# A change to a kernel

A Trainium2 kernel in raw Bass. Each change is traced through the code before it is run; then its result is given, and at the end why.

## The inputs

From the reference program:

~~~python
D_MODEL = 2048
BATCH = 1
SEQ = 256
DEPTH = 1
F32 = jnp.float32
CHUNK = 64
N_META = 16
N_MIXERS = 3
CONV_WIDTH = 31
MLA_HEADS = D_MODEL // 128
MLA_Q_LORA = D_MODEL // 4
MLA_KV_LORA = D_MODEL // 8
MLA_NOPE = 128
MLA_ROPE = 64
MLA_V = 128
ROPE_THETA = 10000.0
Q_BLOCK = 128
HGRN_HEAD_DIM = 128
HGRN_HEADS = D_MODEL // HGRN_HEAD_DIM
HGRN_BLOCK = 16
N_EXPERTS = 32
N_GROUPS = 4
EXPERTS_PER_GROUP = N_EXPERTS // N_GROUPS
TOP_K = 2
EXPERT_FF = D_MODEL // 4
MOE_BLOCK = 256
DEEPNORM_ALPHA = (2 * DEPTH) ** 0.25
DEEPNORM_BETA = (8 * DEPTH) ** -0.25
N_CONV_LAYERS = len(range(0, DEPTH, N_MIXERS))
N_MLA_LAYERS = len(range(1, DEPTH, N_MIXERS))
N_HGRN_LAYERS = len(range(2, DEPTH, N_MIXERS))
LN_EPS = 1e-5
RMS_EPS = 1e-6
kernel_name = 'hybrid_chunk_causal_conv_mla_hgrn2_moe'
~~~

The reference program's inputs, by name, type and shape:

~~~text
x: float32 [1, 256, 2048]
meta_tokens: float32 [16, 2048]
ln_mix_g: float32 [1, 2048]
ln_mix_b: float32 [1, 2048]
ln_ffn_g: float32 [1, 2048]
ln_ffn_b: float32 [1, 2048]
conv_pw1_w: float32 [1, 2048, 4096]
conv_pw1_b: float32 [1, 4096]
conv_dw_w: float32 [1, 31, 2048]
conv_dw_b: float32 [1, 2048]
conv_ln_g: float32 [1, 2048]
conv_ln_b: float32 [1, 2048]
conv_pw2_w: float32 [1, 2048, 2048]
conv_pw2_b: float32 [1, 2048]
mla_wdq: float32 [0, 2048, 512]
mla_q_norm_g: float32 [0, 512]
mla_wuq: float32 [0, 512, 3072]
mla_wdkv: float32 [0, 2048, 320]
mla_kv_norm_g: float32 [0, 256]
mla_wukv: float32 [0, 256, 4096]
mla_wo: float32 [0, 2048, 2048]
hgrn_w_in: float32 [0, 2048, 8192]
hgrn_lb_logits: float32 [1, 2048]
hgrn_norm_g: float32 [0, 128]
hgrn_wo: float32 [0, 2048, 2048]
router_w: float32 [2048, 32]
router_b: float32 [32]
moe_w_gate: float32 [1, 32, 2048, 512]
moe_w_up: float32 [1, 32, 2048, 512]
moe_w_down: float32 [1, 32, 512, 2048]
~~~

## The kernel

This version passes the check below. Parts that the changes do not touch are left out, as marked.

~~~python
import concourse.bass as bass
from concourse import mybir
from concourse.bass import ds
from contextlib import ExitStack
D = 2048
SEQ = 256
META = 16
LEN = META + SEQ
TAPS = 31
E = 32
GROUPS = 4
PER = E // GROUPS
FF = 512
P = 128
KT = D // P
TT = SEQ // P
SLOTS = 64
BLOCKS = SEQ // SLOTS
ALPHA = 2.0 ** 0.25
LN_EPS = 1e-5
PAD = TAPS - 1 - META
PAR = 5 + TAPS
RING = 12
RAW = 4
PARTS = 4
W1_CHUNKS = 2 * KT
W_CHUNKS = W1_CHUNKS + KT
QUAD = 4
QUADS = E // QUAD
LOOKUPS = BLOCKS + 1
PW2_LEAD = 2
N_CONSTS = 9
ACT_TAPS = 5
POOL_SUMS = 3
DVE_TAPS = TAPS - ACT_TAPS
TERMS = 17
PAIR_OF = (0, 1, 2, 1)
TILE_OPS = 1 + DVE_TAPS + 2
TAP_OPS = 4 * TILE_OPS
def build(nc, xT_in, x_in, par_in, w1, w2, b2, ln1_g, ln1_b, ln2_g, ln2_b, rw_in, rb_in, wg, wu, wd, out):
    f32, bf16, u32, i32 = mybir.dt.float32, mybir.dt.bfloat16, mybir.dt.uint32, mybir.dt.int32
    f32r = mybir.dt.float32r
    ALU, ACT, AX = mybir.AluOpType, mybir.ActivationFunctionType, mybir.AxisListType
    ctx = ExitStack()
    with ctx:
        def sb(name, shape, dt=f32):
            return ctx.enter_context(nc.sbuf_tensor(name, shape, dt))
        def sem(name):
            return ctx.enter_context(nc.semaphore(name))
        def under(name, shape):
            with nc.sbuf_tensor(name, shape, f32r) as tensor:
                return tensor
        ring_r = under("ring_r", [P, RING, 2048])
        ring = sb("ring", [P, RING, 2048])
        xT_r = under("xT_r", [P, KT, LEN])
        x_lo = xT_r[:, :, :]
        s_hi = xT_r[:, :, 0:SEQ]
        xT = sb("xT", [P, KT, LEN])
# ... lines 59 to 62 left out
        x_hi = under("x_hi", [P, KT, LEN])
# ... lines 64 to 78 left out
        before = sb("before", [P, P], bf16)
# ... lines 80 to 117 left out
        def by_k(t, g):
            return h[:, t, g * 1024:(g + 1) * 1024].rearrange("p (n c) -> p c n", c=8)
        xgT = gain_bias[:, :, :].rearrange("p a (k i s) -> p (a k) i s", i=QUAD, s=SLOTS)
        expert_sb = xT[:, :, :].rearrange("p k t -> p (k t)")
        y = expert_sb[:, 0:D]
        act_sb, mid = expert_sb[:, D:D + 256], expert_sb[:, D + 256:D + 512]
        midT = expert_sb[:, D + 512:D + 768].rearrange("p (c s) -> p c s", c=2)
        result = ring[:, 0:TT, :]
        ps = ctx.enter_context(nc.psum_tensor("ps", [P, 8, 512], f32))
        taps_a, taps_b = ps[:, 6, 0:SEQ], ps[:, 6, SEQ:2 * SEQ]
        ps_mean, ps_var = ps[:, 7, 0:SEQ], ps[:, 6, 0:SEQ]
        ps_gu, ps_mid, ps_pT = ps[:, 0, :], ps[:, 1, 0:256], ps[:, 1, 256:512]
        ps_y, ps_x, ps_add = ps[:, 2:4, :], ps[:, 4:6, :], ps[:, 6:8, :]
        arrived = [sem(f"arrived{s}") for s in range(RING)]
        freed = [sem(f"freed{s}") for s in range(RING)]
        xT_in_s = [sem("xT_lo"), sem("xT_hi")]
        par_s, x_s, b2_s, gain_s, bias_s, rw_s, rb_s = (
            sem(n) for n in ("par_in", "x_in", "b2_in", "gain_in", "bias_in", "rw_in", "rb_in"))
        consts = sem("consts")
        marks = sem("marks")
        x_hi_s, x_lo_s = sem("x_hi_s"), sem("x_lo_s")
        w_hi = sem("w_hi")
        w_lo = sem("w_lo")
        w_used = sem("w_used")
        primed = sem("primed")
        s_hi_s, s_lo_s = sem("s_hi_s"), sem("s_lo_s")
        glu_s = sem("glu_s")
        taps = sem("taps")
        pool_terms = sem("pool_terms")
        pooled = sem("pooled")
        sums = sem("sums")
        centred = sem("centred")
        squared = sem("squared")
        var_in = sem("var_in")
        root = sem("root")
        var_ready = sem("var_ready")
        root_made = sem("root_made")
        pool_steps = sem("pool_steps")
        scaled = sem("scaled")
        silu_c = sem("silu_c")
        pw2 = sem("pw2")
# ... lines 159 to 177 left out
        add_ps = sem("add_ps")
        added = sem("added")
        act_done = sem("act_done")
        mid_done = sem("mid_done")
        midT_ps = sem("midT_ps")
        midT_sb = sem("midT_sb")
        y_sb = [sem("y_sb_act"), sem("y_sb_dve")]
        all_added = sem("all_added")
        total_0 = sem("total_0")
        gain2_s, bias2_s = sem("gain2_in"), sem("bias2_in")
        out_ready = sem("out_ready")
        out_s = sem("out_s")
        block = ctx.enter_context(nc.Block())
        def wait(eng, s, value):
            if isinstance(value, int) and value <= 0:
                return
            eng.wait_ge(s, value)
        w1_v = w1.rearrange("(k p) n -> p k n", p=P)
        def raw_slot(n):
            return n % RAW
        def hi_slot(n):
            return RAW + 2 * (n % PARTS)
        def lo_slot(n):
            return RAW + 2 * (n % PARTS) + 1
        wg_v = wg.rearrange("e (g p c) n -> e g p (c n)", g=2, c=8)
        wu_v = wu.rearrange("e (g p c) n -> e g p (c n)", g=2, c=8)
        wd_v = wd.rearrange("e (f p) n -> e f p n", p=P)
        CHUNKS = []
        for g in range(2):
            for c0 in (0, 4):
                CHUNKS += [("gate", g, c0), ("up", g, c0)]
        CHUNKS += [("down", f, 0) for f in range(4)]
        def slot_of(j):
            return j % RING
        def landed_before(s):
            return W_CHUNKS // RAW if s < RAW else 0
        def chunk_used(eng, j, items):
            if not (isinstance(items, int) and items <= 0):
                eng.wait_ge(freed[slot_of(j)], items)
        def signal_of(j):
            return slot_of(j + 1 if CHUNKS[j][0] == "gate" else j)
        def n_is_first(n):
            return isinstance(n, int) and n == 0
        UP_END, DOWN_END = 7, 11
        def expert_of(m):
            return m % E
        def block_of(m):
            return m // E
        def load_quads(eng):
            eng.wait_ge(pairs_s, 1)
            return eng.value_load(quads_i[0:1, 0:1], min_val=QUADS, max_val=BLOCKS * QUADS)
        def load_last_pair(eng):
            return eng.value_load(quads_i[0:1, 1:2], min_val=2 * QUADS - 1, max_val=2 * BLOCKS * QUADS - 1)
        @block.sync
        def _(sp):
            def pw1_chunks(i, xT_v=None):
                for c in range(8):
                    col = (c % 2) * D + (4 * i + c // 2) * P
                    wait(sp, w_lo, 8 * i + c - RAW + 1)
                    sp.dma_start(ring[:, raw_slot(c), :].rearrange("p (k n) -> p k n", k=KT),
                                 w1_v[:, :, ds(col, P)]).then_inc(arrived[raw_slot(c)], 16)
                    if xT_v is not None and c == 0:
                        sp.dma_start(xT[:, 8:16, :], xT_v[:, 8:16, :]).then_inc(xT_in_s[1], 16)
                        sp.dma_start(par[:, :], par_in).then_inc(par_s, 16)
            def pw2_chunk(k):
                n = W1_CHUNKS + k
                sp.wait_ge(w_lo, n - RAW + 1)
                sp.dma_start(ring[:, raw_slot(n), :], w2[k * P:(k + 1) * P, :]).then_inc(arrived[raw_slot(n)], 16)
            xT_v = xT_in.rearrange("(k p) t -> p k t", p=P)
            sp.dma_start(xT[:, 0:8, :], xT_v[:, 0:8, :]).then_inc(xT_in_s[0], 16)
            pw1_chunks(0, xT_v)
            sp.dma_start(b2_row, b2).then_inc(b2_s, 16)
            with sp.Fori(1, KT // 4) as i:
                pw1_chunks(i)
            for k in range(RAW):
                pw2_chunk(k)
            sp.wait_ge(w_used, W1_CHUNKS)
            sp.dma_start(h[:, :, :], x_in.rearrange("(t p) d -> p t d", p=P)).then_inc(x_s, 16)
            sp.dma_start(gain, ln1_g.broadcast_to([P, D])).then_inc(gain_s, 16)
            sp.dma_start(rw[:, :], rw_in).then_inc(rw_s, 16)
            sp.dma_start(rb[:, :], rb_in.broadcast_to([P, E])).then_inc(rb_s, 16)
            for k in range(RAW, KT):
                pw2_chunk(k)
                if k == RAW + 3:
                    sp.wait_ge(primed, 1)
                    sp.dma_start(bias, ln1_b.broadcast_to([P, D])).then_inc(bias_s, 16)
            def expert_chunks(n):
                e = expert_of(n)
                for j, (kind, a, c0) in enumerate(CHUNKS):
                    s = slot_of(j)
                    if n_is_first(n) and s < RAW:
                        sp.wait_ge(w_lo, W_CHUNKS - RAW + s + 1)
                    elif n_is_first(n):
                        sp.wait_ge(w_used, W_CHUNKS - PARTS + (s - RAW) // 2 + 1)
                    else:
                        sp.wait_ge(freed[signal_of(j)], n)
                    if kind == "down":
                        src = wd_v[ds(e, 1), a, :, :].rearrange("o p n -> (o p) n")
                    else:
                        src = (wg_v if kind == "gate" else wu_v)[ds(e, 1), a, :, c0 * FF:(c0 + 4) * FF]\
                            .rearrange("o p n -> (o p) n")
                    sp.dma_start(ring[:, s, :], src).then_inc(arrived[s], 16)
            def quad(i):
                for q in range(QUAD):
                    expert_chunks(QUAD * i + q)
            quad(0)
            quads = load_quads(sp)
            with sp.Fori(1, QUADS) as i:
                quad(i)
            with sp.If(quads > QUADS):
# ... lines 288 to 301 left out
        def _(pool):
            n_marks = [0]
            def mark(ins):
                n_marks[0] += 1
                ins.then_inc(marks, 1)
                pool.wait_ge(marks, n_marks[0])
            def const(ins):
                ins.then_inc(consts, 1)
# ... lines 310 to 325 left out
            const(nc.gpsimd.iota(slot_no[:, :, :], [[SLOTS, LOOKUPS], [1, SLOTS]], base=0,
                                 channel_multiplier=0, **fl))
            def low(n, c):
                pool.wait_ge(w_hi, n + 1)
                nc.gpsimd.tensor_tensor(ring_r[:, lo_slot(c), :], ring[:, raw_slot(c), :],
                                        ring_r[:, hi_slot(c), :].bitcast(f32), ALU.subtract).then_inc(w_lo, 1)
            def pool_sum(tile):
                steps = (POOL_SUMS - 1) * tile
                pool.wait_ge(pool_terms, tile + 1)
                nc.gpsimd.tensor_tensor(terms[:, 0:2, :], terms[:, 0:2, :], terms[:, 2:4, :], ALU.add
                                        ).then_inc(pool_steps, 1)
                pool.wait_ge(pool_steps, steps + 1)
                nc.gpsimd.tensor_tensor(terms[:, 0, :], terms[:, 0, :], terms[:, 1, :], ALU.add
                                        ).then_inc(pool_steps, 1)
                pool.wait_ge(pool_steps, steps + 2)
                nc.gpsimd.tensor_tensor(terms[:, 0, :], terms[:, 0, :], terms[:, 4, :], ALU.add).then_inc(pooled, 1)
            def low_pass(i):
                for j in range(4):
                    low(8 * i + 2 * j + PARTS, 2 * j % 4)
                    low(8 * i + 2 * j + 1 + PARTS, (2 * j + 1) % 4)
                    pool_sum(4 * i + j)
            def inverse_root(count, dst, var):
                pool.wait_ge(var_ready, count)
                nc.gpsimd.tensor_tensor(dst, var, minus_half[:, 0:1], ALU.pow).then_inc(root_made, 1)
            for n in range(PARTS):
                low(n, n)
            with pool.Fori(0, KT // 4) as i:
                low_pass(i)
            for n in range(W1_CHUNKS + PARTS, W_CHUNKS):
                low(n, n % 4)
            for norm in range(2):
                for t in range(TT):
                    inverse_root(1 + norm * TT + t, rstd[:, t:t + 1], mv[:, t, 1:2])
                if norm == 0:
                    pool.wait_ge(h_hi_0, 2)
                    pool.wait_ge(w_used, W_CHUNKS)
                    for g in range(2):
                        part = slice(8 * g, 8 * g + 8)
                        nc.gpsimd.tensor_tensor(h_lo[:, 0, part, :], by_k(0, g), h_hi[:, 0, part, :].bitcast(f32),
                                                ALU.subtract).then_inc(h_lo_0, 1)
        @block.scalar
        def _(act):
            def preload(func):
                act.preload_act_table(func)
            def high(n, c):
                act.wait_ge(arrived[raw_slot(c)], 16 * (n - c) // RAW + 16 * (c // RAW) + 16)
                wait(act, w_used, n - PARTS + 1)
                nc.scalar.activation(ring_r[:, hi_slot(c), :], ring[:, raw_slot(c), :], ACT.Copy
                                     ).then_inc(w_hi, 1)
            preload(ACT.Sigmoid)
            for half in range(2):
                act.wait_ge(xT_in_s[half], 16)
                nc.scalar.activation(x_hi[:, 8 * half:8 * half + 8, :], xT[:, 8 * half:8 * half + 8, :], ACT.Copy
                                     ).then_inc(x_hi_s, 1)
                high(half, half)
            for n in range(2, PARTS):
                high(n, n)
            act.wait_ge(par_s, 16)
            def gates_of(i):
                for j in range(4):
                    high(8 * i + 2 * j + PARTS, 2 * j + PARTS)
                    act.wait_ge(w_used, 8 * i + 2 * j + 2)
                    if j < 2:
                        wait(act, taps, (i - 1) * TAP_OPS + (j + 2) * TILE_OPS + 1)
                    else:
                        act.wait_ge(taps, i * TAP_OPS + (j - 2) * TILE_OPS + 1)
                    nc.scalar.activation(glu_sig[:, j % 2, :], ps[:, 2 * PAIR_OF[j] + 1, 0:LEN], ACT.Sigmoid,
                                         bias=par[:, ds((4 * i + j) * PAR + 1, 1)]).then_inc(glu_s, 1)
                    high(8 * i + 2 * j + 1 + PARTS, 2 * j + 1 + PARTS)
                    act.wait_ge(taps, i * TAP_OPS + j * TILE_OPS + 1)
                    for m in range(ACT_TAPS):
                        k = DVE_TAPS + m
                        ins = nc.scalar.activation(terms[:, m, :], u[:, j % 2, k:k + SEQ], ACT.Copy,
# ... lines 399 to 411 left out
            for k in range(KT):
                act.wait_ge(scaled, k // 4 + 1)
                nc.scalar.activation(conv[:, k, :], conv[:, k, :], ACT.Silu,
                                     scale=par[:, k * PAR + 3:k * PAR + 4],
                                     bias=par[:, k * PAR + 4:k * PAR + 5]).then_inc(silu_c, 1)
            for n in range(W1_CHUNKS + PARTS, W_CHUNKS):
                high(n, n)
            for n in range(4):
                t, half = n // 2, n % 2
                if n == 2:
                    for g in range(2):
                        nc.scalar.activation(h_hi[:, 0, 8 * g:8 * g + 8, :], by_k(0, g), ACT.Copy).then_inc(h_hi_0, 1)
                    act.wait_ge(logits, 1)
                    nc.scalar.activation(logit_parts[:, 0:P], ps[:, 0, 0:P], ACT.Copy).then_inc(logit_sb, 1)
                act.wait_ge(hT_ps, n + 1)
                nc.scalar.activation(hT[:, 8 * half:8 * half + 8, t * P:(t + 1) * P],
# ... lines 428 to 434 left out
            def copy_x(i):
                chunk_used(act, UP_END, QUAD * i)
                for b in range(8):
                    act.wait_ge(x_ps, 8 * i + b + 1)
                    nc.scalar.activation(xgT[:, 2 * b:2 * b + 2, :, :], ps_x[:, b % 2, :].rearrange(
                        "p (k i s) -> p k i s", k=2, s=SLOTS), ACT.Copy).then_inc(x_sb, 1)
            def quad(i):
                for q in range(QUAD):
                    n = QUAD * i + q
                    chunk_used(act, UP_END, n + 1)
                    wait(act, mid_done, n)
                    nc.scalar.activation(act_sb, ps_gu[:, 0:256], ACT.Silu).then_inc(act_done, 1)
                    if q == QUAD - 1:
                        copy_x(i + 1)
                    chunk_used(act, DOWN_END, n + 1)
                    wait(act, add_ps, 8 * (2 * i + q // 2))
                    half = slice(q % 2 * SLOTS, (q % 2 + 1) * SLOTS)
                    nc.scalar.activation(y[half, 0:1024], ps_y[0:SLOTS, :, :].rearrange("p b n -> p (b n)"), ACT.Copy
                                         ).then_inc(y_sb[0], 1)
            copy_x(0)
# ... lines 455 to 461 left out
        def _(dve):
            n_step, n_root = [0], [0]
            def done(ins):
                n_step[0] += 1
                ins.then_inc(step, 1)
                dve.wait_ge(step, n_step[0])
            def inverse_root(root, var, tmp):
                n_root[0] += 1
                dve.wait_ge(root_made, n_root[0])
                refine(root, var, tmp)
            def refine(root, var, tmp):
                done(nc.vector.tensor_tensor(tmp, root, root, ALU.mult))
                done(nc.vector.tensor_tensor(tmp, tmp, var, ALU.mult))
                done(nc.vector.tensor_scalar(tmp, tmp, -0.5, 1.5, ALU.mult, ALU.add))
                done(nc.vector.tensor_tensor(root, root, tmp, ALU.mult))
            done(nc.vector.memset(u[:, :, 0:PAD], 0.0))
            for half in range(2):
                dve.wait_ge(x_hi_s, half + 1)
                part = slice(8 * half, 8 * half + 8)
                nc.vector.tensor_tensor(x_lo[:, part, :], xT[:, part, :], x_hi[:, part, :].bitcast(f32),
                                        ALU.subtract).then_inc(x_lo_s, 1)
            dve.wait_ge(par_s, 16)
            def conv_pass(i):
                for j in range(4):
                    at = (4 * i + j) * PAR
                    count = (4 * i + j) * TILE_OPS
                    wait(dve, taps, count)
                    dve.wait_ge(glu_s, 4 * i + j + 1)
                    nc.vector.scalar_tensor_tensor(
                        out=u[:, j % 2, PAD:PAD + LEN], in0=ps[:, 2 * PAIR_OF[j], 0:LEN],
                        scalar=par[:, at:at + 1], in1=glu_sig[:, j % 2, :],
                        op0=ALU.add, op1=ALU.mult).then_inc(taps, 1)
                    dve.wait_ge(taps, count + 1)
                    for k in range(DVE_TAPS):
                        tap = par[:, at + 5 + k:at + 6 + k]
                        src, dst = u[:, j % 2, k:k + SEQ], (taps_a, taps_b)[k % 2]
                        if k == 0:
                            ins = nc.vector.tensor_scalar(dst, src, tap, par[:, at + 2:at + 3],
                                                          ALU.mult, ALU.add)
                        elif k == 1:
                            ins = nc.vector.tensor_scalar(dst, src, tap, None, ALU.mult)
                        else:
                            dve.wait_ge(taps, count + k)
                            ins = nc.vector.scalar_tensor_tensor(out=dst, in0=src, scalar=tap, in1=dst,
                                                                 op0=ALU.mult, op1=ALU.add)
                        ins.then_inc(taps, 1)
                    tile = conv[:, 4 * i + j, :]
                    dve.wait_ge(pooled, 4 * i + j + 1)
                    dve.wait_ge(taps, count + 1 + DVE_TAPS)
                    nc.vector.tensor_tensor(tile, taps_a, terms[:, 0, :], ALU.add).then_inc(taps, 1)
                    dve.wait_ge(taps, count + 2 + DVE_TAPS)
                    nc.vector.tensor_tensor(tile, taps_b, tile, ALU.add).then_inc(taps, 1)
# ... lines 514 to 517 left out
            for c in range(4):
                part = conv[:, 4 * c:4 * c + 4, :]
                nc.vector.tensor_tensor(part, part, mean_sb.rearrange("p (o t) -> p o t", o=1)
                                        .broadcast_to([P, 4, SEQ]), ALU.subtract).then_inc(centred, 1)
            dve.wait_ge(sums, 2)
            nc.vector.tensor_scalar(var_c, ps_var, LN_EPS, None, ALU.add).then_inc(var_in, 1)
            dve.wait_ge(root, 1)
            done(nc.vector.reciprocal(rstd_c, rstd_c))
            refine(rstd_c, var_c, newton)
            def split_tiles(c):
                dve.wait_ge(silu_c, 4 * c + 4)
                part = slice(4 * c, 4 * c + 4)
                nc.vector.tensor_copy(s_hi[:, part, :], conv[:, part, :]).then_inc(s_hi_s, 1)
                dve.wait_ge(s_hi_s, c + 1)
                nc.vector.tensor_tensor(s_lo[:, part, :], conv[:, part, :], s_hi[:, part, :].bitcast(f32),
                                        ALU.subtract).then_inc(s_lo_s, 1)
            for c in range(4):
                part = conv[:, 4 * c:4 * c + 4, :]
# ... lines 536 to 539 left out
            split_tiles(3)
            def norm_stats(t, src, bank_done=None):
                for c in range(4):
                    if bank_done:
                        bank_done(c)
                    ins = nc.vector.bn_stats(stats[:, t, c, :], src[:, c])
                done(ins)
                done(nc.vector.bn_aggr(mv[:, t, :], stats[:, t, :, :].rearrange("p c s -> p (c s)")))
                nc.vector.tensor_scalar(mv[:, t, 1:2], mv[:, t, 1:2], LN_EPS, None, ALU.add).then_inc(var_ready, 1)
                inverse_root(rstd[:, t:t + 1], mv[:, t, 1:2], norm_tmp)
            def norm_apply(t, ready, src, scaled_by_gain, dst):
                first = []
                for c in range(5):
                    if c < 4:
                        nc.vector.scalar_tensor_tensor(out=scaled_by_gain[:, c, :], in0=src[:, c, :],
                                                       scalar=mv[:, t, 0:1], in1=gain[:, c * 512:(c + 1) * 512],
                                                       op0=ALU.subtract, op1=ALU.mult).then_inc(step, 1)
                        n_step[0] += 1
                        first.append(n_step[0])
                    if c > 0:
                        cols = slice((c - 1) * 512, c * 512)
                        dve.wait_ge(step, first[c - 1])
                        nc.vector.scalar_tensor_tensor(out=dst[:, cols], in0=scaled_by_gain[:, c - 1, :],
                                                       scalar=rstd[:, t:t + 1], in1=bias[:, cols],
                                                       op0=ALU.mult, op1=ALU.add).then_inc(ready, 1)
            dve.wait_ge(gain_s, 16)
            dve.wait_ge(bias_s, 16)
            for t in range(TT):
                def bank_done(c):
                    if 4 * t + c < 7:
                        dve.wait_ge(pw2, 4 * t + c + 1)
                    else:
                        dve.wait_ge(w_used, W_CHUNKS)
                norm_stats(t, ps[:, 4 * t:4 * t + 4, :], bank_done)
                banks = ps[:, 4 * t:4 * t + 4, :]
# ... lines 575 to 583 left out
            dve.wait_ge(logits, 2)
            nc.vector.tensor_copy(logit_parts[:, P:2 * P], ps[:, 1, 0:P]).then_inc(logit_sb, 1)
            dve.wait_ge(logits_T, 1)
            nc.vector.tensor_reduce(score[:, :, :], ps[:, 2, 0:SEQ].rearrange("p (t g e) -> p t e g", t=TT, g=4),
# ... lines 588 to 630 left out
            def pick_slots(i):
                wait(dve, x_ps, 8 * i)
                wait(dve, weighted, i)
                nc.vector.tensor_tensor(
                    pick[:, :, :, :],
                    slot_no[:, ds(block_of(QUAD * i), 1), :].rearrange("p (o i) s -> p o i s", o=1)
                    .broadcast_to([P, TT, QUAD, SLOTS]),
                    rank[:, :, ds(expert_of(QUAD * i), QUAD)].rearrange("p t (i o) -> p t i o", o=1)
                    .broadcast_to([P, TT, QUAD, SLOTS]), ALU.is_equal).then_inc(picked_s, 1)
# ... lines 640 to 668 left out
            def add_rows(p, banks):
                for k in banks:
                    dve.wait_ge(add_ps, 8 * p + k + 1)
                    part = h[:, k // 4, k % 4 * 512:(k % 4 + 1) * 512]
                    nc.vector.tensor_tensor(part, part, ps_add[:, k % 2, :], ALU.add).then_inc(added, 1)
            def quad(i):
                dve.wait_ge(picked_s, i + 1)
                wait(dve, pT_ps, 2 * i)
                nc.vector.tensor_tensor(
                    pick_w[:, :, :, :], pick[:, :, :, :].bitcast(f32),
# ... lines 679 to 681 left out
                if isinstance(i, int):
                    dve.wait_ge(h_lo_0, 2)
                    dve.wait_ge(h_split_1, 4)
                    nc.vector.tensor_scalar(h[:, :, :], h[:, :, :], ALPHA, None, ALU.mult).then_inc(total_0, 1)
                    dve.wait_ge(total_0, 1)
                for q in range(QUAD):
                    n = QUAD * i + q
                    pair = 2 * i + q // 2
                    combines = q % 2 == 0 and not (q == 0 and isinstance(i, int))
                    dve.wait_ge(act_done, n + 1)
                    wait(dve, midT_ps, n)
                    nc.vector.tensor_tensor(mid, act_sb, ps_gu[:, 256:512], ALU.mult).then_inc(mid_done, 1)
                    if combines:
# ... lines 695 to 700 left out
                    if q % 2 == 1:
                        dve.wait_ge(pT_ps, pair + 1)
                        wait(dve, add_ps, 8 * pair)
                        nc.vector.tensor_copy(pickT[:, :, :], ps_pT.rearrange("p (t c) -> p t c", t=TT)
                                              ).then_inc(pT_sb, 1)
                    chunk_used(dve, DOWN_END, n + 1)
                    wait(dve, add_ps, 8 * pair)
                    nc.vector.tensor_copy(y[q % 2 * SLOTS:(q % 2 + 1) * SLOTS, 1024:2048],
                                          ps_y[SLOTS:P, :, :].rearrange("p b n -> p (b n)")).then_inc(y_sb[1], 1)
            quad(0)
            with dve.Fori(1, QUADS) as i:
                quad(i)
            with dve.If(quads > QUADS):
                with dve.Fori(QUADS, quads) as i:
                    quad(i)
            add_rows(last_pair, range(8))
            dve.drain().then_inc(all_added, 1)
            dve.wait_ge(all_added, 1)
            dve.wait_ge(gain2_s, 16)
            dve.wait_ge(bias2_s, 16)
            for t in range(TT):
                src = h[:, t, :].rearrange("p (c n) -> p c n", c=4)
                norm_stats(t, src)
                norm_apply(t, out_ready, src, result[:, t, :].rearrange("p (c n) -> p c n", c=4), result[:, t, :])
        @block.tensor
        def _(pe):
            def pw1_pass(i):
                for c in range(8):
                    j = c // 2
                    first = isinstance(i, int) and c == 0
                    before_i, before_j = {0: (i - 1, 0), 1: (i - 1, 3), 2: (i - 1, 2), 3: (i, 1)}[j]
                    bank = 2 * PAIR_OF[j] + c % 2
                    if c % 2 == 0:
                        wait(pe, taps, before_i * TAP_OPS + before_j * TILE_OPS + 1)
                    else:
                        wait(pe, glu_s, 4 * before_i + before_j + 1)
                    w_parts = [ring_r[:, s, :].rearrange("p (k n) -> p k n", k=KT) for s in (hi_slot(c), lo_slot(c))]
                    n = 8 * i + c
                    for part, (w_part, x_part) in enumerate(((0, x_hi), (0, x_lo), (1, x_hi))):
                        if part == 0:
                            pe.wait_ge(w_hi, n + 1)
                        if part == 2:
                            pe.wait_ge(w_lo, n + 1)
                        for k in range(KT):
                            if first and part < 2 and k % 8 == 0:
                                pe.wait_ge((x_hi_s, x_lo_s)[part], k // 8 + 1)
                            mm = nc.tensor.matmul(ps[:, bank, 0:LEN], w_parts[w_part][:, k, :], x_part[:, k, :],
                                                  start=(part == 0 and k == 0), stop=(part == 2 and k == KT - 1))
                    mm.then_inc(w_used, 1)
            pw1_pass(0)
            with pe.Fori(1, KT // 4) as i:
                pw1_pass(i)
            def prime_bias(bank):
                nc.tensor.matmul(ps[:, bank, :], ones[0:1, :], b2_row[:, bank % 4 * 512:(bank % 4 + 1) * 512],
                                 start=True, stop=False)
            def prime_x(bank):
                return nc.tensor.matmul(ps[:, bank, :], ident_alpha[:, :],
                                        h[:, bank // 4, bank % 4 * 512:(bank % 4 + 1) * 512], start=False, stop=False)
            def mean_part(k):
                pe.wait_ge(taps, (k // 4) * TAP_OPS + (k % 4 + 1) * TILE_OPS)
                return nc.tensor.matmul(ps_mean, mean_w[:, :], conv[:, k, :], start=(k == 0),
                                        stop=(k == KT - 1))
            pe.wait_ge(consts, N_CONSTS)
            pe.wait_ge(b2_s, 16)
            pe.wait_ge(taps, 3 * TAP_OPS + 2 * TILE_OPS + 1)
            for bank in (0, 1, 4, 5):
                prime_bias(bank)
            pe.wait_ge(taps, 3 * TAP_OPS + 3 * TILE_OPS + 1)
            for bank in (2, 3):
                prime_bias(bank)
            for k in range(KT - 1):
                mean_part(k)
            pe.wait_ge(x_s, 16)
            for bank in range(1):
                prime_x(bank)
            mean_part(KT - 1).then_inc(sums, 1)
            for bank in range(1, 3):
                prime_x(bank)
            for k in range(KT):
                if k % 4 == 0:
                    pe.wait_ge(squared, k // 4 + 1)
                mm = nc.tensor.matmul(ps_var, mean_w[:, :], squares[:, k, :], start=(k == 0),
                                      stop=(k == KT - 1))
            mm.then_inc(sums, 1)
            for bank in range(3, 6):
                prime_x(bank)
            pe.wait_ge(var_in, 1)
            for bank in range(6, 8):
                prime_bias(bank)
                mm = prime_x(bank)
            mm.then_inc(primed, 1)
            def pw2_part(t, k):
                n = W1_CHUNKS + k
                parts = ((s_hi, hi_slot(n)), (s_lo, hi_slot(n)), (s_hi, lo_slot(n)))
                order = [(part, nb) for nb in range(4) for part in range(3)] if k == KT - 1 \
                    else [(part, nb) for part in range(3) for nb in range(4)]
                for at, (part, nb) in enumerate(order):
                    if t == 0 and k % 4 == 0 and (part, nb) == (1, 0):
                        pe.wait_ge(s_lo_s, k // 4 + 1)
                    if t == 0 and (part, nb) == (2, 0):
                        pe.wait_ge(w_lo, n + 1)
                    s_part, slot = parts[part]
                    mm = nc.tensor.matmul(ps[:, 4 * t + nb, :], s_part[:, k, t * P:(t + 1) * P],
                                          ring_r[:, slot, nb * 512:(nb + 1) * 512],
                                          start=False, stop=(k == KT - 1 and part == 2))
                    if k == KT - 1 and part == 2 and at < len(order) - (1 if t == 1 else 0):
                        mm.then_inc(pw2, 1)
                return mm
            for step_k in range(KT + PW2_LEAD):
                if step_k < KT:
                    k = step_k
                    if k % 4 == 0:
                        pe.wait_ge(s_hi_s, k // 4 + 1)
                    pe.wait_ge(w_hi, W1_CHUNKS + k + 1)
                    pw2_part(0, k)
                if step_k >= PW2_LEAD:
                    k = step_k - PW2_LEAD
                    pw2_part(1, k).then_inc(w_used, 1)
            def keep_clock(count):
                for _ in range(count):
                    nc.tensor.matmul(ps[:, 3, :], ident[:, :], h[:, 0, 0:512], start=True, stop=True)
            pe.wait_ge(rw_s, 16)
            for t in range(TT):
                for k in range(KT):
                    if k % 4 == 0:
                        pe.wait_ge(h_ready, 4 * t + k // 4 + 1)
                    mm = nc.tensor.transpose(ps[:, 4 * t + k // 4, (k % 4) * P:(k % 4 + 1) * P],
                                             h[:, t, k * P:(k + 1) * P], ident[:, :])
                    if k % 8 == 7:
                        mm.then_inc(hT_ps, 1)
                pe.wait_ge(hT_sb, 2 + 2 * t)
                for k in range(KT):
                    cg = k % 4
                    mm = nc.tensor.matmul(ps[cg * E:(cg + 1) * E, t, 0:P], rw[:, k * E:(k + 1) * E],
                                          hT[:, k, t * P:(t + 1) * P], start=(k < 4), stop=(k >= KT - 4))
                mm.then_inc(logits, 1)
                pe.wait_ge(logit_sb, t + 1)
                mm = nc.tensor.transpose(ps[:, 2, t * P:(t + 1) * P], logit_parts[:, t * P:(t + 1) * P], ident[:, :])
                if t == 0:
                    keep_clock(4)
            mm.then_inc(logits_T, 1)
            keep_clock(4)
            pe.wait_ge(routed_s, 1)
            nc.tensor.matmul(ps[:, 2, 0:E], before[:, :], routed[:, 0, :], start=True, stop=True)
            nc.tensor.matmul(ps[:, 2, E:2 * E], ones_b[:, :], routed[:, 0, :], start=True, stop=False)
            nc.tensor.matmul(ps[:, 2, E:2 * E], before[:, :], routed[:, 1, :], start=False, stop=True)
# ... lines 847 to 849 left out
            def gather(i, banks):
                pe.wait_ge(picked_s, i + 1)
                for b in banks:
                    wait(pe, x_sb, 8 * i + b - 1)
                    for kk in range(2):
                        for at, (part, t) in enumerate(((h_hi, 0), (h_hi, 1), (h_lo, 0), (h_lo, 1))):
                            mm = nc.tensor.matmul(ps_x[:, b % 2, kk * 256:(kk + 1) * 256],
                                                  part[:, t, 2 * b + kk, :],
                                                  pick[:, t, :, :].rearrange("p i s -> p (i s)"),
                                                  start=(at == 0), stop=(at == 3))
                    mm.then_inc(x_ps, 1)
            def chunk_landed(j, n):
                s = slot_of(j)
                pe.wait_ge(arrived[s], 16 * (landed_before(s) + n) + 16)
                return s
            def combine(p, banks):
                pe.wait_ge(y_sb[0], 2 * p + 2)
                pe.wait_ge(y_sb[1], 2 * p + 2)
                pe.wait_ge(pT_sb, p + 1)
                for k in banks:
                    t, cb = k // 4, k % 4
                    wait(pe, added, 8 * p + max(k - 1, 0))
                    nc.tensor.matmul(ps_add[:, k % 2, :], pickT[:, t, :], y[:, cb * 512:(cb + 1) * 512],
                                     start=True, stop=True).then_inc(add_ps, 1)
            def quad(i):
                for q in range(QUAD):
                    n = QUAD * i + q
                    pair = 2 * i + q // 2
                    combines = q % 2 == 0 and not (q == 0 and isinstance(i, int))
                    wait(pe, act_done, n)
                    wait(pe, mid_done, n)
                    for j in range(0, 8, 2):
                        kind, g, c0 = CHUNKS[j]
# ... lines 883 to 886 left out
                        for c in range(4):
                            for hh in range(2):
                                mm = nc.tensor.matmul(
# ... lines 890 to 892 left out
                                    start=(j == 0 and c == 0), stop=(j == 6 and c == 3))
                        mm.then_inc(freed[s + 1], 1)
                    if combines:
                        combine(pair - 1, range(0, 4))
                    if q % 2 == 1:
                        pe.wait_ge(weighted, i + 1)
                        wait(pe, pT_sb, pair)
                        for t in range(TT):
                            mm = nc.tensor.transpose(ps_pT[:, t * P:(t + 1) * P],
                                                     pick_w[:, t, q - 1:q + 1, :].rearrange("p i s -> p (i s)"),
                                                     ident[:, :])
                        mm.then_inc(pT_ps, 1)
                    if q == QUAD - 1:
                        gather(i + 1, range(0, 4))
                    pe.wait_ge(mid_done, n + 1)
                    wait(pe, midT_sb, n)
                    for c in range(2):
                        mm = nc.tensor.transpose(ps_mid[:, c * P:(c + 1) * P], mid[:, c * P:(c + 1) * P], ident[:, :])
                    mm.then_inc(midT_ps, 1)
                    if combines:
                        combine(pair - 1, range(4, 8))
                    if q == QUAD - 1:
                        gather(i + 1, range(4, 8))
                    pe.wait_ge(midT_sb, n + 1)
                    wait(pe, y_sb[0], n)
                    wait(pe, y_sb[1], n)
                    for f in range(4):
                        s = chunk_landed(8 + f, n)
                        for nb in range(2):
                            for g in range(2):
                                mm = nc.tensor.matmul(ps_y[g * SLOTS:(g + 1) * SLOTS, nb, :],
                                                      midT[:, f % 2, (f // 2) * SLOTS:(f // 2 + 1) * SLOTS],
                                                      ring[:, s, g * 1024 + nb * 512:g * 1024 + (nb + 1) * 512],
                                                      start=(f == 0), stop=(f == 3))
                        mm.then_inc(freed[s], 1)
            pe.wait_ge(h_hi_0, 2)
            pe.wait_ge(h_split_1, 4)
# ... lines 930 to 940 left out
def kernel(**inputs):
# ... lines 942 to 960 left out
    args = [nc.dram_tensor(n, a.shape, _mybir.dt.from_np(a.dtype), kind="ExternalInput").ap()
            for n, a in arrays.items()]
    out = nc.dram_tensor("out", (SEQ, D), _mybir.dt.float32, kind="ExternalOutput").ap()
# ... lines 964 to 967 left out
~~~

## The check

Each version is built for the chip and then run in the instruction-level simulator with its race detector on. The run must end, and the outputs must be finite and agree with the reference within bounds. A version can fail by a data race, a semaphore race, a deadlock, NaN or inf, wrong values, a read of memory that it has not written, or a refusal by the build. The simulator fills memory that was never written with NaN and refuses most reads of bytes that still belong to an earlier tile. The race detector takes semaphore waits and drains, with what follows from them, as order. Queue order serves between TensorE's matmuls and transposes, except in the row-tile case below; on another engine it does not order a compute instruction's write after an earlier compute instruction's read, whatever the distance. It also counts as data races, when nothing orders them, two engines on one PSUM bank and 32-partition quadrant, reads included; two matmuls from different row tiles of one tiling mode into one bank and quadrant; and two Pool instructions in which different Q7 cores both read or both write the same 16 partitions, the cores being counted from each operand's start partition. A wait on an engine's compute instruction covers its earlier compute instructions. Most reads of SBUF or PSUM bytes last written under another tensor's name are refused, padding included.

## Change 1, to the kernel above

~~~diff
--- before.py
+++ after.py
@@ -137,7 +137,7 @@
         marks = sem("marks")
         x_hi_s, x_lo_s = sem("x_hi_s"), sem("x_lo_s")
         w_hi = sem("w_hi")
-        w_lo = sem("w_lo")
+        w_lo, w_lo_dve = sem("w_lo"), sem("w_lo_dve")
         w_used = sem("w_used")
         primed = sem("primed")
         s_hi_s, s_lo_s = sem("s_hi_s"), sem("s_lo_s")
@@ -193,6 +193,15 @@
                 return
             eng.wait_ge(s, value)
         w1_v = w1.rearrange("(k p) n -> p k n", p=P)
+        DVE_LOWS = (1, 3)
+        def low_made(eng, n):
+            if isinstance(n, int) and n <= max(DVE_LOWS):
+                if n in DVE_LOWS:
+                    eng.wait_ge(w_lo_dve, DVE_LOWS.index(n) + 1)
+                else:
+                    eng.wait_ge(w_lo, n + 1 - sum(m < n for m in DVE_LOWS))
+            else:
+                eng.wait_ge(w_lo, n + 1 - len(DVE_LOWS))
         def raw_slot(n):
             return n % RAW
         def hi_slot(n):
@@ -233,18 +242,19 @@
             def pw1_chunks(i, xT_v=None):
                 for c in range(8):
                     col = (c % 2) * D + (4 * i + c // 2) * P
-                    wait(sp, w_lo, 8 * i + c - RAW + 1)
+                    if not (isinstance(i, int) and c < RAW):
+                        low_made(sp, 8 * i + c - RAW)
                     sp.dma_start(ring[:, raw_slot(c), :].rearrange("p (k n) -> p k n", k=KT),
                                  w1_v[:, :, ds(col, P)]).then_inc(arrived[raw_slot(c)], 16)
-                    if xT_v is not None and c == 0:
-                        sp.dma_start(xT[:, 8:16, :], xT_v[:, 8:16, :]).then_inc(xT_in_s[1], 16)
+                    if xT_v is not None and c < 2:
+                        sp.dma_start(xT[:, 8 * c:8 * c + 8, :], xT_v[:, 8 * c:8 * c + 8, :]).then_inc(xT_in_s[c], 16)
+                    if xT_v is not None and c == 2:
                         sp.dma_start(par[:, :], par_in).then_inc(par_s, 16)
             def pw2_chunk(k):
                 n = W1_CHUNKS + k
-                sp.wait_ge(w_lo, n - RAW + 1)
+                low_made(sp, n - RAW)
                 sp.dma_start(ring[:, raw_slot(n), :], w2[k * P:(k + 1) * P, :]).then_inc(arrived[raw_slot(n)], 16)
             xT_v = xT_in.rearrange("(k p) t -> p k t", p=P)
-            sp.dma_start(xT[:, 0:8, :], xT_v[:, 0:8, :]).then_inc(xT_in_s[0], 16)
             pw1_chunks(0, xT_v)
             sp.dma_start(b2_row, b2).then_inc(b2_s, 16)
             with sp.Fori(1, KT // 4) as i:
@@ -266,7 +276,7 @@
                 for j, (kind, a, c0) in enumerate(CHUNKS):
                     s = slot_of(j)
                     if n_is_first(n) and s < RAW:
-                        sp.wait_ge(w_lo, W_CHUNKS - RAW + s + 1)
+                        low_made(sp, W_CHUNKS - RAW + s)
                     elif n_is_first(n):
                         sp.wait_ge(w_used, W_CHUNKS - PARTS + (s - RAW) // 2 + 1)
                     else:
@@ -348,7 +358,8 @@
                 pool.wait_ge(var_ready, count)
                 nc.gpsimd.tensor_tensor(dst, var, minus_half[:, 0:1], ALU.pow).then_inc(root_made, 1)
             for n in range(PARTS):
-                low(n, n)
+                if n not in DVE_LOWS:
+                    low(n, n)
             with pool.Fori(0, KT // 4) as i:
                 low_pass(i)
             for n in range(W1_CHUNKS + PARTS, W_CHUNKS):
@@ -374,10 +385,10 @@
                                      ).then_inc(w_hi, 1)
             preload(ACT.Sigmoid)
             for half in range(2):
+                high(half, half)
                 act.wait_ge(xT_in_s[half], 16)
                 nc.scalar.activation(x_hi[:, 8 * half:8 * half + 8, :], xT[:, 8 * half:8 * half + 8, :], ACT.Copy
                                      ).then_inc(x_hi_s, 1)
-                high(half, half)
             for n in range(2, PARTS):
                 high(n, n)
             act.wait_ge(par_s, 16)
@@ -480,6 +491,10 @@
                 part = slice(8 * half, 8 * half + 8)
                 nc.vector.tensor_tensor(x_lo[:, part, :], xT[:, part, :], x_hi[:, part, :].bitcast(f32),
                                         ALU.subtract).then_inc(x_lo_s, 1)
+                n = DVE_LOWS[half]
+                dve.wait_ge(w_hi, n + 1)
+                nc.vector.tensor_tensor(ring_r[:, lo_slot(n), :], ring[:, raw_slot(n), :],
+                                        ring_r[:, hi_slot(n), :].bitcast(f32), ALU.subtract).then_inc(w_lo_dve, 1)
             dve.wait_ge(par_s, 16)
             def conv_pass(i):
                 for j in range(4):
@@ -724,30 +739,37 @@
                 norm_apply(t, out_ready, src, result[:, t, :].rearrange("p (c n) -> p c n", c=4), result[:, t, :])
         @block.tensor
         def _(pe):
-            def pw1_pass(i):
-                for c in range(8):
+            def pw1_part(n, c, bank, part, ks):
+                w_part, x_part = ((0, x_hi), (0, x_lo), (1, x_hi))[part]
+                w = ring_r[:, (hi_slot(c), lo_slot(c))[w_part], :].rearrange("p (k n) -> p k n", k=KT)
+                if part == 0:
+                    pe.wait_ge(w_hi, n + 1)
+                if part == 2:
+                    low_made(pe, n)
+                for k in ks:
+                    mm = nc.tensor.matmul(ps[:, bank, 0:LEN], w[:, k, :], x_part[:, k, :],
+                                          start=(part == 0 and k == 0), stop=(part == 2 and k == KT - 1))
+                return mm
+            def pw1_pass(i, begin=0):
+                for c in range(begin, 8):
                     j = c // 2
-                    first = isinstance(i, int) and c == 0
                     before_i, before_j = {0: (i - 1, 0), 1: (i - 1, 3), 2: (i - 1, 2), 3: (i, 1)}[j]
-                    bank = 2 * PAIR_OF[j] + c % 2
                     if c % 2 == 0:
                         wait(pe, taps, before_i * TAP_OPS + before_j * TILE_OPS + 1)
                     else:
                         wait(pe, glu_s, 4 * before_i + before_j + 1)
-                    w_parts = [ring_r[:, s, :].rearrange("p (k n) -> p k n", k=KT) for s in (hi_slot(c), lo_slot(c))]
-                    n = 8 * i + c
-                    for part, (w_part, x_part) in enumerate(((0, x_hi), (0, x_lo), (1, x_hi))):
-                        if part == 0:
-                            pe.wait_ge(w_hi, n + 1)
-                        if part == 2:
-                            pe.wait_ge(w_lo, n + 1)
-                        for k in range(KT):
-                            if first and part < 2 and k % 8 == 0:
-                                pe.wait_ge((x_hi_s, x_lo_s)[part], k // 8 + 1)
-                            mm = nc.tensor.matmul(ps[:, bank, 0:LEN], w_parts[w_part][:, k, :], x_part[:, k, :],
-                                                  start=(part == 0 and k == 0), stop=(part == 2 and k == KT - 1))
+                    for part in range(3):
+                        mm = pw1_part(8 * i + c, c, 2 * PAIR_OF[j] + c % 2, part, range(KT))
                     mm.then_inc(w_used, 1)
-            pw1_pass(0)
+            for half in range(2):
+                ks = range(8 * half, 8 * half + 8)
+                for c in range(2):
+                    for part in range(3):
+                        pe.wait_ge((x_hi_s, x_lo_s, x_hi_s)[part], half + 1)
+                        mm = pw1_part(c, c, c, part, ks)
+                    if half == 1:
+                        mm.then_inc(w_used, 1)
+            pw1_pass(0, begin=2)
             with pe.Fori(1, KT // 4) as i:
                 pw1_pass(i)
             def prime_bias(bank):
~~~

### Trace

1. Hunks in order.
 - Semaphores: `w_lo_dve` is added beside `w_lo`.
 - Helper: `DVE_LOWS = (1, 3)` and `low_made(eng, n)` translate a chunk number into a wait.
 - SP `pw1_chunks`, `pw2_chunk`, `expert_chunks`: waits go through `low_made`. The xT halves are loaded after chunks 0 and 1, `par` after chunk 2.
 - Pool: the first loop skips n = 1 and 3.
 - ACT: `high(half, half)` moves ahead of the x_hi copies.
 - DVE: makes lows 1 and 3, writing `ring_r` lo slots 7 and 11 wait-ordered on `w_hi`.
 - PE: `pw1_part`; chunks 0 and 1 interleave by halves in banks 0 and 1; `pw1_pass(0, begin=2)`.

2. New meaning of `w_lo`. Pool now makes lows 0, 2, 4, 5, ..., 47. Counts after each: low 0 gives 1, low 2 gives 2, low 4 gives 3, low n gives n − 1 for n ≥ 4. The final value is 46, where it was W_CHUNKS = 48. `low_made` gives n=0: w_lo ≥ 1; n=2: 3 − 1 = 2; n=1, 3: w_lo_dve ≥ 1, 2; n=4: 3; n=47: 46. Each matches. Each semaphore has one incrementing engine.

3. SP loads. Chunks 0 to 3 wait for nothing. Chunk 4 waits low 0, chunk 5 waits w_lo_dve ≥ 1, chunk 6 w_lo ≥ 2, chunk 7 w_lo_dve ≥ 2. In the Fori at i=1, c=0 the register branch waits 8 + 0 − 4 + 1 − 2 = 3, which is low 4. At i=3, c=7, n=27 waits w_lo ≥ 26, which is low 27. Every raw slot is rewritten only after its low has read it, and that low followed its `high` through `w_hi`. Closed.

4. Start-up cycle? ACT: high 0 needs `arrived[0]`, then x_hi half 0 needs `xT_in_s[0]`, then high 1, x_hi half 1, highs 2 and 3; all those DMAs issue with no wait. DVE: x_lo half 0 after x_hi_s 1, low 1 after w_hi 2, x_lo half 1, low 3 after w_hi 4. No engine waits on PE here. Closed by `wait(act, w_used, n - PARTS + 1)`, whose value is at most 0 for n < 4.

5. DVE's new instructions: are the operands legal and ordered? Inputs are `ring` raw slot n (DMA under `ring`) and `ring_r` hi slot n (ACT under `ring_r`); the output is `ring_r` lo slot n, 2048 fp32 words on 128 partitions. All start in quadrant 0, so the cross-quadrant hang of the Trainium skill's VectorE page does not arise. The next writer of lo slot 1 is Pool's low 5, after w_hi 6; ACT's high 5 waited w_used ≥ 2, and PE's chunk 1 waited w_lo_dve ≥ 1. The same chain protects the hi slot. No race.

6. PE's interleaving. Bank c for c = 0, 1 equals the old `2 * PAIR_OF[0] + c % 2`. `start` falls only at half 0, part 0, k=0; `stop` only at half 1, part 2, k=15. By the Trainium skill's PSUM page a `first_mm` clears only its own 2 KiB bank, so bank 1's start leaves bank 0's sum alone. Waits x_hi_s, x_lo_s cover each half. `w_used` rises to 1 and 2 only in half 1, after each chunk's last matmul, so high 4 and high 5 remain safe. `pw1_pass(0, begin=2)`: c=2 waits taps −TAP_OPS + 3·TILE_OPS + 1, negative and skipped; c=6 waits TILE_OPS + 1 as before. Closed.

7. Were all readers of `w_lo` converted? In the printed code the waits stood in `pw1_chunks`, `pw2_chunk`, `expert_chunks`, `pw1_pass`, and also in `pw2_part`: `if t == 0 and (part, nb) == (2, 0): pe.wait_ge(w_lo, n + 1)`. The last PE hunk ends at `prime_bias`, before `pw2_part`, and no other hunk reaches it. It keeps the raw value with n = 32 + k.

8. What that wait now means: w_lo ≥ n + 1 is met by low n + 2, two chunks ahead. k=0: w_lo ≥ 33 needs low 34, whose `high(34)` waits w_used ≥ 31; the pw1 phase gave 32, so it passes. k=1: w_lo ≥ 34 needs low 35, whose high waits w_used ≥ 32; it passes.

9. k=2: n = 34, w_lo ≥ 35 needs low 36. Low 36 waits w_hi ≥ 37, and `high(36, 36)` waits w_used ≥ 36 − 4 + 1 = 33. Where does the 33rd w_used come from? From `pw2_part(1, 0).then_inc(w_used, 1)`, at step_k = 2 because PW2_LEAD = 2, and in that trip it comes after `pw2_part(0, 2)`. So PE stands in `pw2_part(0, 2)` on low 36, low 36 stands on high 36, and high 36 stands on PE's later matmul. PE issues in program order, so the cycle has no exit.

10. Could something else raise `w_lo`? Its printed increment is `low`, on Pool; the Pool loops run 0, 2, then 4 to 35, then 36 to 47. Even without the cycle, k=15 would ask for w_lo ≥ 48 against a final 46. Lines left out cannot help unless one raises `w_lo`, and the passing version's exact count of 48 leaves no room for one: SP's old `W_CHUNKS - RAW + s + 1` treated 48 as the last low.

11. Weighing. The new low on DVE, the moved loads and the split accumulation are all ordered. The unconverted wait in `pw2_part` is stuck on every schedule, at k=2 of the second pointwise product, before any output exists. No race or uninitialised read appears before it. The forecast is a deadlock among TensorE, ScalarE and Pool.

Verdict before the run: it deadlocks (chance of passing: 2 in 100).

### Result

The version deadlocked.

~~~text
DeadlockException: Deadlock detected!
simulate(): machine quiescent with 65 timeline(s) still parked — deadlock:
  core 0 I-1294: parked on SemWait { wait: SyncWait { sync_type: semaphore, id: 140, ant_name: Some("w_used"), wait_mode: sem_ge_imm, wait_value: Some(33), wait_reg: None }, receive_overhead_ns: 8 }
  core 0 I-171: parked on SemWait { wait: SyncWait { sync_type: semaphore, id: 138, ant_name: Some("w_lo"), wait_mode: sem_ge_imm, wait_value: Some(35), wait_reg: None }, receive_overhead_ns: 0 }
  core 0 I-2586: parked on SemWait { wait: SyncWait { sync_type: semaphore, id: 158, ant_name: Some("pw2"), wait_mode: sem_ge_imm, wait_value: Some(1), wait_reg: None }, receive_overhead_ns: 7 }
[cut]
~~~

## Trying a fix

Step 7 found the unconverted wait in `pw2_part`, and step 9 the cycle. The message's w_lo ≥ 35 is that wait at n = 34, likely TensorE's; w_used ≥ 33 is `high(36, 36)` on ScalarE; pw2 ≥ 1 is VectorE's `bank_done`, merely downstream. The wait needs `low_made`'s translation.

~~~diff
--- before.py
+++ after.py
@@ -821,5 +821,5 @@
                         pe.wait_ge(s_lo_s, k // 4 + 1)
                     if t == 0 and (part, nb) == (2, 0):
-                        pe.wait_ge(w_lo, n + 1)
+                        low_made(pe, n)
                     s_part, slot = parts[part]
                     mm = nc.tensor.matmul(ps[:, 4 * t + nb, :], s_part[:, k, t * P:(t + 1) * P],
~~~

With n = 34 the wait becomes w_lo ≥ 33, met by low 34 itself, whose high needs only w_used ≥ 31; n = 47 asks for 46, the final count. Each later low n needs w_used ≥ n - 3, given two trips earlier. No other printed wait on `w_lo` keeps the raw count. The remaining risk is a second fault hidden behind the deadlock: an order among VectorE's new lows, or a reader of `w_lo` in the left-out lines. Chance of passing: 85 in 100.

The patched version passed the check.

The run confirms that converting the wait in `pw2_part` cures the deadlock; the patched version was not run on a chip. All of change 1 stays, with no order added beyond the need. The try gave the message's `w_lo` 35 to TensorE as likely, but `pw2_chunk(8)` also asks `low_made(sp, n - RAW)` for 35. I-171 is far below ScalarE's I-1294 and VectorE's I-2586, and TensorE's block comes after both, so SP fits better. TensorE's own wait is then not among the printed lines of the message; the parked w_used ≥ 33 and the pass after this one line changed are what place it in `pw2_part`.

## Why change 1 failed

The deciding rule comes from the code: a wait's constant must be recomputed from the count to which the needed increment now brings the semaphore; a larger one is harmless only where the later increment does not depend on the waiter. Before the change low n brought `w_lo` to n + 1, so `pe.wait_ge(w_lo, n + 1)` asked for the low of its own chunk, whose high needed only matmuls already issued. A chip would hang too (not run); the Trainium skill's hang page lists unsatisfiable semaphore waits as a cause.

The trace in hindsight. Step 9 decided it, on step 7's find that `pw2_part` was not converted, and both hold. Step 10's second shortfall, 48 against a final 46 at k = 15, is gone in the patched version, which asks for 46. Step 10's claim that left-out lines raise `w_lo` no further was inference; the parked wait for 35 and the pass agree with it. The pass also supports steps 3 to 6 in the simulator, for the DVE lows, moved loads and interleaved banks, though no run tested these hunks alone.

To carry over. When some increments of a counting semaphore move to a second semaphore, list every wait on the old one, in later phases too, and recompute its value, or put the wait on the second semaphore where the increment that it needs has moved there; a stale wait asks for a later producer, which may itself need the waiter, or for a count that is never reached.
